# A change to a kernel

A Trainium2 kernel in raw Bass. Each change is traced through the code before it is run; then its result is given, and at the end why.

## The inputs

From the reference program:

~~~python
D_MODEL = 2048
BATCH = 1
SEQ = 512
DEPTH = 1
CHUNK = 64
MIX_WIDTH = D_MODEL
RET_WIDTH = MIX_WIDTH // 2
LRU_WIDTH = MIX_WIDTH - RET_WIDTH
RET_HEADS = 8
RET_HEAD_DIM = RET_WIDTH // RET_HEADS
LRU_BLOCKS = 8
LRU_BLOCK_DIM = LRU_WIDTH // LRU_BLOCKS
CONV_WIDTH = 4
LRU_C = 8.0
ROPE_BASE = 10000.0
PEER_HEADS = 8
PEER_QUERY_DIM = 256
PEER_HALF = PEER_QUERY_DIM // 2
N_KEYS = 128
N_EXPERTS = N_KEYS * N_KEYS
PEER_TOPK = 16
PEER_TOKEN_BLOCK = 128
IN_COLS = 4 * RET_WIDTH + 2 * LRU_WIDTH
DN_ALPHA = (2.0 * DEPTH) ** 0.25
DN_BETA = (8.0 * DEPTH) ** -0.25
LN_EPS = 1e-5
GN_EPS = 1e-6
kernel_name = "hybrid_retention_rglru_peer_deepnorm"
~~~

The reference program's inputs, by name, type and shape:

~~~text
x: float32 [1, 512, 2048]
positions: int32 [1, 512]
w_in: float32 [1, 2048, 6144]
w_out: float32 [1, 2048, 2048]
conv_w: float32 [1, 4, 1024]
conv_b: float32 [1, 1024]
w_ra: float32 [1, 8, 128, 128]
b_ra: float32 [1, 1024]
w_ri: float32 [1, 8, 128, 128]
b_ri: float32 [1, 1024]
lru_lambda: float32 [1, 1024]
ln1_g: float32 [1, 2048]
ln1_b: float32 [1, 2048]
w_pq: float32 [1, 2048, 2048]
sub_keys: float32 [1, 8, 2, 128, 128]
peer_u: float32 [1, 16384, 2048]
peer_v: float32 [1, 16384, 2048]
ln2_g: float32 [1, 2048]
ln2_b: float32 [1, 2048]
~~~

## The kernel

This version passes the check below. Parts that the changes do not touch are left out, as marked.

~~~python
from contextlib import ExitStack
import concourse.bass as bass
from concourse import mybir
F32 = mybir.dt.float32
I32 = mybir.dt.int32
U32 = mybir.dt.uint32
ALU = mybir.AluOpType
ACT = mybir.ActivationFunctionType
AX = mybir.AxisListType
P = 128
SEQ = 512
D = 2048
TT = SEQ // P
KT = D // P
HEADS = 8
CHUNK = 64
K = 16
NKEYS = 128
NW = 4
BANK = 512
COLS = 512
NG = 8
ALPHA = 2.0 ** 0.25
LN_EPS = 1e-5
GN_EPS = 1e-6
LRU_C = 8.0
NEG = -3.0e38
ROUND = 1.5 * 2.0 ** 23
U_VG, U_LRU, U_QK, U_OUT, U_PQ, U_END = 0, 16, 32, 48, 64, 80
def two_pi_parts():
    import math
    parts, rest = [], 2 * math.pi
    for n in range(4):
        step = 2.0 ** (-9 - 12 * n)
        part = float(int(rest / step)) * step if n < 3 else rest
        parts.append(part)
        rest -= part
    return parts
def build(nc, x_tok, x_t, positions, w_units, gate_w, chan, sub_t, ln1_t, ln_rows, peer_u, peer_v,
          ident_c, decay_c, freq_c, iota_c, out):
    ctx = ExitStack()
    with ctx:
        def sb(name, shape, dt=F32):
            return ctx.enter_context(nc.sbuf_tensor(name, shape, dt))
        def sem(name):
            return ctx.enter_context(nc.semaphore(name))
        big = sb("big", [P, KT * SEQ + 2 * NKEYS])
        vg = sb("vg", [P, TT, D])
        ring = sb("ring", [P, NG, D])
        h_tok = sb("h_tok", [P, TT, D])
        rows = sb("rows", [P, 2, D])
        work = sb("work", [P, 10 * BANK])
        mid = sb("mid", [P, 4 * BANK])
        ident = sb("ident", [P, P])
        iota = sb("iota", [P, K])
        chan_sb = sb("chan_sb", [P, 8, HEADS])
        c8 = sb("c8", [P, HEADS])
        small = sb("small", [P, 128])
        topk = sb("topk", [P, 200])
        gates = sb("gates", [P, 2, K])
        eidx = sb("eidx", [P, 2, K], U32)
        freq = sb("freq", [P, 1])
        ln1_col = sb("ln1_col", [P, 2, KT])
        xT = big[:, 0:KT * SEQ].rearrange("p (k t) -> p k t", k=KT)
        keys = big[:, :].rearrange("p (g n) -> p g n", n=2 * NKEYS)
        keys_by_unit = big[:, 0:KT * SEQ].rearrange("p (t m n) -> p t m n", t=TT, n=NKEYS)
        hT = vg[:, :, :].rearrange("p t d -> p (t d)").rearrange("p (k t) -> p k t", k=KT)
        mixT = ring[:, 0:4, :].rearrange("p s d -> p (s d)").rearrange("p (k t) -> p k t", k=KT)
        wslot = [ring[:, NG - NW + s, :] for s in range(NW)]
# ... lines 70 to 77 left out
        probs = work[:, 6 * BANK:10 * BANK].rearrange("p (i t) -> p i t", i=TT)
        normed = mid[:, 2 * BANK:3 * BANK].rearrange("p (c e) -> p c e", c=TT)
        qpT = [w[0], w[1]]
        diag = work[:, 0:4 * BANK].rearrange("p (j t) -> p j t", j=K)
        y_out = work[:, 4 * BANK:8 * BANK]
        s_cp, s_low = work[:, 4096:4352], work[:, 4352:4480]
        cand, cand_low = work[:, 4480:4736], work[:, 4736:4992]
        pick = mid[:, 0:256].rearrange("p (k j) -> p k j", j=K)
        pick2 = mid[:, 256:512].rearrange("p (k j) -> p k j", j=K)
        alpha_id = mid[:, 512:640]
        act_u = mid[:, 640:656]
        act_g = mid[:, 656:672]
        wgt = mid[:, 672:688]
        v1, v2 = topk[:, 0:16], topk[:, 16:32]
        i1, i2, ci = topk[:, 32:48].bitcast(U32), topk[:, 48:64].bitcast(U32), topk[:, 64:80].bitcast(U32)
        i1f, i2f = topk[:, 80:96], topk[:, 96:112]
        vs = topk[:, 112:128]
        c1, c2 = topk[:, 128:144].bitcast(U32), topk[:, 144:160].bitcast(U32)
        cf, e1 = topk[:, 160:176], topk[:, 176:192]
        ssum, rsum = topk[:, 192:193], topk[:, 193:194]
        stats = small[:, 0:96].rearrange("p (t c s) -> p t c s", t=TT, c=4)
        mv = small[:, 96:104].rearrange("p (t s) -> p t s", t=TT)
        sd, rstd = small[:, 104:108], small[:, 108:112]
# ... lines 101 to 103 left out
        psum = ctx.enter_context(nc.psum_tensor("psum", [P, 8, BANK], F32))
        def bank(n):
            return psum[:, n, :]
        x_landed = [sem(f"x_landed{n}") for n in range(4)]
        w_landed = [sem(f"w_landed{n}") for n in range(NW)]
        consts_landed = sem("consts_landed")
# ... lines 110 to 113 left out
        rows2_landed = sem("rows2_landed")
        sub_landed = sem("sub_landed")
        units_done = sem("units_done")
# ... lines 117 to 133 left out
        var_ready = sem("var_ready")
        sd_ready = sem("sd_ready")
# ... lines 136 to 140 left out
        ln1_normed = sem("ln1_normed")
        h_tr = sem("h_tr")
        h_copied = sem("h_copied")
        h_ready = sem("h_ready")
        qp_copied = sem("qp_copied")
        key_mm = sem("key_mm")
        keys_copied = sem("keys_copied")
        picked = sem("picked")
        exp_in = sem("exp_in")
        exp_out = sem("exp_out")
        g_landed = [sem(f"g_landed{n}") for n in range(NG)]
        slot_seen_free = sem("slot_seen_free")
        u_used = sem("u_used")
        v_used = sem("v_used")
        gelu_out = sem("gelu_out")
        diag_ready = sem("diag_ready")
        acc_read = sem("acc_read")
        y_ready = sem("y_ready")
        y_stored = sem("y_stored")
        y_free = sem("y_free")
        out_v = out.rearrange("b (t p) d -> (b t) p d", p=P)
        block = ctx.enter_context(nc.Block())
        @block.sync
        def _(sp):
            for s in range(NW):
                sp.dma_start(xT[:, 4 * s:4 * s + 4, :], x_t[s]).then_inc(x_landed[s], 16)
                sp.dma_start(wslot[s], w_units[s]).then_inc(w_landed[s], 16)
            with sp.Fori(1, U_END // NW) as r:
                for s in range(NW):
                    sp.wait_ge(units_done, NW * r + s + 1 - NW)
                    sp.dma_start(wslot[s], w_units[NW * r + s]).then_inc(w_landed[s], 16)
            sp.sem_inc(y_free, 1)
            with sp.Fori(0, TT) as t:
                sp.wait_ge(y_ready, t + 1)
                sp.dma_start(out_v[t], y_out).then_inc(y_stored, 16)
                sp.wait_ge(y_stored, 16 * (t + 1))
                sp.sem_inc(y_free, 1)
        @block.scalar
        def _(act):
            act.dma_start(chan_sb[:, :, :], chan).then_inc(consts_landed, 16)
            act.dma_start(freq[:, :], freq_c).then_inc(consts_landed, 16)
            act.dma_start(pos_i, positions.partition_broadcast(P)).then_inc(consts_landed, 16)
            act.dma_start(ident[:, :], ident_c).then_inc(consts_landed, 16)
            act.dma_start(iota[:, :], iota_c).then_inc(consts_landed, 16)
            act.dma_start(ln1_col[:, :, :], ln1_t).then_inc(consts_landed, 16)
            act.dma_start(decay, decay_c).then_inc(decay_landed, 16)
            act.dma_start(h_tok[:, :, :], x_tok).then_inc(tok_landed, 16)
            act.wait_ge(lam_ready, 1)
            act.activation(lam[2], lam[1], ACT.Exp, scale=-1.0).then_inc(lam_ready, 1)
# ... lines 190 to 230 left out
            def peer_q(n, p):
                act.wait_ge(units_done, U_PQ + n + 1)
                if not isinstance(n, int) or n >= 2:
                    act.wait_ge(key_mm, n - 1)
                act.activation(qpT[p], bank(p), ACT.Copy).then_inc(qp_copied, 1)
            def peer_s(n, p):
                act.wait_ge(key_mm, n + 1)
                act.activation(keys_by_unit[:, :, bass.ds(n, 1), :].rearrange("p t a n -> p t (a n)"),
                               bank(2 + p).rearrange("p (t n) -> p t n", t=TT),
                               ACT.Copy).then_inc(keys_copied, 1)
# ... lines 241 to 246 left out
                    peer_q(4 * r + m, m % 2)
                    peer_s(4 * r + m - 1, (m - 1) % 2)
            peer_s(15, 1)
            act.wait_ge(h_ready, 1)
            act.dma_start(rows[:, :, :], ln_rows[2:4].partition_broadcast(P)).then_inc(rows2_landed, 16)
            def softmax(g):
                act.wait_ge(exp_in, g + 1)
                act.activation(e1, cf, ACT.Exp, accum_out=ssum).then_inc(exp_out, 1)
            softmax(0)
            with act.Fori(0, TT) as t:
                with act.Fori(0, HEADS) as h:
                    act.wait_ge(u_used, (t * HEADS + h) * K + K)
                    act.activation(act_g, act_u, ACT.Gelu_apprx_tanh).then_inc(gelu_out, 1)
                    softmax(t * HEADS + h + 1)
                act.wait_ge(var_ready, HEADS + 2 + t)
                act.activation(sd[:, 0:1], sd[:, 0:1], ACT.Sqrt).then_inc(sd_ready, 1)
        @block.gpsimd
        def _(pool):
            for p in range(2):
                pool.dma_start(wgate[:, p, :, :], gate_w[p]).then_inc(gate_landed[p], 16)
            with pool.Fori(1, HEADS // 2) as r:
                for p in range(2):
                    pool.wait_ge(gates_mm, 2 * r + p - 1)
                    pool.dma_start(wgate[:, p, :, :], gate_w[2 * r + p]).then_inc(gate_landed[p], 16)
            def gather(slot, table, par, j):
                pool.sem_inc(slot_seen_free, 1)
                pool.indirect_dma_start(ring[:, slot, :], None, table,
                                        bass.IndirectOffsetOnAxis(eidx[:, par, j:j + 1], 0)
                                        ).then_inc(g_landed[slot], 16)
            with pool.Fori(0, TT * HEADS // 2) as r:
                for par in range(2):
                    g = 2 * r + par
                    pool.wait_ge(picked, g + 1)
                    for j in range(K):
                        s = j % NG
                        if j < NG:
                            pool.wait_ge(v_used, K * g + j + NG + 1)
                        else:
                            pool.wait_ge(u_used, K * g + j - NG + 1)
                        gather(s, peer_u, par, j)
                    for j in range(K):
                        s = j % NG
                        if j < NG:
                            pool.wait_ge(u_used, K * g + j + NG + 1)
                        else:
                            pool.wait_ge(v_used, K * g + K + j - NG + 1)
                        gather(s, peer_v, par, j)
        @block.vector
        def _(dve):
            dve.wait_ge(consts_landed, 16 * 6)
            lam_in = chan_sb[:, 7, :]
            dve.scalar_tensor_tensor(out=lam[1], in0=lam_in, scalar=-1.0, in1=lam_in, op0=ALU.mult, op1=ALU.max).then_inc(lam_ready, 1)
            dve.wait_ge(lam_ready, 2)
# ... lines 300 to 349 left out
            def conv(g, p):
                dve.wait_ge(units_done, U_LRU + 2 * g + 1)
                src = bank(4 * p)
                def tap(n):
                    return chan_sb[:, n, bass.ds(g, 1)]
                dve.tensor_scalar(xc[p], src, tap(3), tap(4), ALU.mult, ALU.add)
                for back in range(1, 4):
                    dve.drain()
                    last = dve.scalar_tensor_tensor(out=xc[p][:, back:SEQ], in0=src[:, 0:SEQ - back],
                                                    scalar=tap(3 - back), in1=xc[p][:, back:SEQ],
                                                    op0=ALU.mult, op1=ALU.add)
                last.then_inc(conv_done, 1)
# ... lines 362 to 389 left out
            def rotate(src, dst, done):
                dve.tensor_tensor(rot[0], src, cosT, ALU.mult)
                dve.tensor_tensor(rot[1][0:64], src[64:128], sinT[64:128], ALU.mult)
                dve.tensor_tensor(rot[1][64:128], src[0:64], sinT[0:64], ALU.mult)
                dve.drain()
                dve.tensor_tensor(dst, rot[0], rot[1], ALU.add).then_inc(done, 1)
                dve.drain()
            def rotate_q(h, p):
                dve.wait_ge(units_done, U_QK + 2 * h + 1)
                rotate(bank(p), qT[p], rot_q)
            def rotate_k(h, p):
                dve.wait_ge(units_done, U_QK + 2 * h + 2)
                rotate(bank(2 + p), kT[p], rot_k)
            def mask(h):
                for i in range(TT):
                    n = SEQ - P * i
                    dve.wait_ge(scores_mm, TT * h + i + 1)
                    dve.tensor_tensor(probs[:, i, 0:n], bank(4 + i % 2)[:, 0:n],
                                      decay[:, bass.ds(h, 1), 0:n].rearrange("p a t -> p (a t)"),
                                      ALU.mult).then_inc(masked, 1)
# ... lines 410 to 465 left out
            for t in range(TT):
                dve.tensor_scalar(h_tok[:, t, :], h_tok[:, t, :], mv[:, t, 0:1], rstd[:, t:t + 1],
                                  ALU.subtract, ALU.mult).then_inc(ln1_normed, 1)
            dve.wait_ge(rows_landed, 16)
            dve.wait_ge(h_tr, KT)
            for t in range(TT):
                dve.drain()
                dve.tensor_tensor(h_tok[:, t, :], h_tok[:, t, :], rows[:, 0, :], ALU.mult)
                dve.drain()
                last = dve.tensor_tensor(h_tok[:, t, :], h_tok[:, t, :], rows[:, 1, :], ALU.add)
            last.then_inc(h_ready, 1)
            def top16(vals, idx, src, low):
                dve.max(vals[:, 0:8], src)
                dve.drain()
                dve.max_index(idx[:, 0:8], vals[:, 0:8], src)
                dve.match_replace(low, vals[:, 0:8], src, NEG)
                dve.drain()
                dve.max(vals[:, 8:16], low)
                dve.drain()
                dve.max_index(idx[:, 8:16], vals[:, 8:16], low)
                dve.drain()
            def over_j(ap):
                return ap.rearrange("p (k a) -> p k a", a=1).broadcast_to([P, K, K])
            def over_k(ap):
                return ap.rearrange("p (a j) -> p a j", a=1).broadcast_to([P, K, K])
            def choose(g, par):
                dve.drain()
                dve.tensor_copy(s_cp, keys[:, bass.ds(g, 1), :].rearrange("p a n -> p (a n)"))
                dve.drain()
                top16(v1, i1, s_cp[:, 0:NKEYS], s_low)
                top16(v2, i2, s_cp[:, NKEYS:2 * NKEYS], s_low)
                dve.tensor_tensor(cand.rearrange("p (k j) -> p k j", j=K), over_j(v1), over_k(v2), ALU.add)
                dve.tensor_copy(i1f, i1)
                dve.tensor_copy(i2f, i2)
                dve.drain()
                top16(vs, ci, cand, cand_low)
                dve.tensor_scalar(c1, ci, 4, None, ALU.logical_shift_right)
                dve.tensor_scalar(c2, ci, 15, None, ALU.bitwise_and)
                dve.drain()
                dve.tensor_copy(cf, c1)
                dve.drain()
                dve.tensor_tensor(pick, over_j(cf), over_k(iota[:, :]), ALU.is_equal)
                dve.drain()
                dve.tensor_tensor(pick2, pick, over_k(i1f), ALU.mult)
                dve.drain()
                dve.tensor_reduce(e1, pick2, AX.X, ALU.add)
                dve.tensor_copy(cf, c2)
                dve.drain()
                dve.tensor_tensor(pick, over_j(cf), over_k(iota[:, :]), ALU.is_equal)
                dve.drain()
                dve.tensor_tensor(pick2, pick, over_k(i2f), ALU.mult)
                dve.drain()
                dve.tensor_reduce(cf, pick2, AX.X, ALU.add)
                dve.drain()
                dve.scalar_tensor_tensor(out=eidx[:, par, :], in0=e1, scalar=float(NKEYS), in1=cf,
                                         op0=ALU.mult, op1=ALU.add).then_inc(picked, 1)
                dve.drain()
                dve.tensor_scalar(cf, vs, vs[:, 0:1], None, ALU.subtract).then_inc(exp_in, 1)
                dve.wait_ge(exp_out, g + 1)
                dve.reciprocal(rsum, ssum)
                dve.drain()
                dve.tensor_scalar(gates[:, par, :], e1, rsum, None, ALU.mult)
                dve.drain()
            dve.wait_ge(keys_copied, 2 * HEADS)
            dve.tensor_scalar(alpha_id, ident[:, :], ALPHA, None, ALU.mult)
            dve.memset(keys[:, TT * HEADS, :], 0.0)
            dve.drain().then_inc(acc_read, 1)
            choose(0, 0)
            dve.wait_ge(rows2_landed, 16)
            with dve.Fori(0, TT) as t:
                with dve.Fori(0, HEADS // 2) as hp:
                    for par in range(2):
                        g = t * HEADS + 2 * hp + par
                        row = h_tok[:, bass.ds(t, 1), :].rearrange("p a d -> p (a d)")
                        for j in range(K):
                            s = j % NG
                            dve.wait_ge(g_landed[s], 16 * (4 * g + j // NG + 1))
                            dve.scalar_tensor_tensor(out=ring[:, s, :], in0=ring[:, s, :], scalar=1.0,
                                                     in1=row, op0=ALU.mult, op1=ALU.mult,
                                                     accum_out=act_u[:, j:j + 1]).then_inc(u_used, 1)
                        dve.wait_ge(gelu_out, g + 1)
                        dve.tensor_tensor(wgt, act_g, gates[:, par, :], ALU.mult)
                        dve.drain()
                        dve.wait_ge(v_used, K * g + K)
                        dve.tensor_tensor(diag, ident[:, :].rearrange("p (a t) -> p a t", a=1).broadcast_to([P, K, P]),
                                          wgt.rearrange("p (j a) -> p j a", a=1).broadcast_to([P, K, P]),
                                          ALU.mult).then_inc(diag_ready, 1)
                        choose(g + 1, 1 - par)
                dve.wait_ge(v_used, K * HEADS * (t + 1) + K)
                for c in range(4):
                    dve.bn_stats(stats[:, 0, c, :], bank(c))
                dve.drain()
                dve.bn_aggr(mv[:, 0, :], stats[:, 0, :, :])
                dve.drain()
                dve.tensor_scalar(sd[:, 0:1], mv[:, 0, 1:2], LN_EPS, None, ALU.add).then_inc(var_ready, 1)
                dve.wait_ge(sd_ready, HEADS + 2 + t)
                dve.reciprocal(rstd[:, 0:1], sd[:, 0:1])
                dve.drain()
                dve.wait_ge(y_free, t + 1)
                dve.tensor_scalar(y_out, psum[:, 0:4, :].rearrange("p a n -> p (a n)"), mv[:, 0, 0:1],
                                  rstd[:, 0:1], ALU.subtract, ALU.mult).then_inc(acc_read, 1)
                dve.drain()
                dve.tensor_tensor(y_out, y_out, rows[:, 0, :], ALU.mult)
                dve.drain()
                dve.tensor_tensor(y_out, y_out, rows[:, 1, :], ALU.add).then_inc(y_ready, 1)
        @block.tensor
        def _(pe):
            def stationary_unit(dst, slot, source, wait=None):
                wt = wslot[slot].rearrange("p (k n) -> p k n", n=P)
                for k in range(KT):
                    if wait is not None:
                        pe.wait_ge(wait, k + 1)
                    mm = pe.matmul(dst, wt[:, k, :], source[:, k, :], start=(k == 0), stop=(k == KT - 1))
                mm.then_inc(units_done, 1)
# ... lines 580 to 602 left out
            def lru_gates(g, p):
                pe.wait_ge(gate_landed[p], 8 * (g - p) + 16)
                pe.wait_ge(conv_done, g + 1)
                pe.matmul(bank(4 * p + 2), wgate[:, p, 0, :], xc[p], start=True, stop=True)
                pe.matmul(bank(4 * p + 3), wgate[:, p, 1, :], xc[p], start=True, stop=True).then_inc(gates_mm, 1)
            def lru_block(g, p, first):
                pe.wait_ge(w_landed[2 * p], 16 * (U_LRU // 4) + 8 * (g - p) + 16)
                if not first:
                    pe.wait_ge(lru_done, g - 1)
                stationary_unit(bank(4 * p), 2 * p, xT)
            def lru_block_gr(g, p):
                pe.wait_ge(w_landed[2 * p + 1], 16 * (U_LRU // 4) + 8 * (g - p) + 16)
                stationary_unit(bank(4 * p + 1), 2 * p + 1, xT)
# ... lines 616 to 628 left out
            def head_q(h, p, first):
                pe.wait_ge(w_landed[2 * p], 16 * (U_QK // 4) + 8 * (h - p) + 16)
                if not first:
                    pe.wait_ge(rot_q, h - 1)
                stationary_unit(bank(p), 2 * p, xT)
            def head_k(h, p, first):
                pe.wait_ge(w_landed[2 * p + 1], 16 * (U_QK // 4) + 8 * (h - p) + 16)
                if not first:
                    pe.wait_ge(rot_k, h - 1)
                stationary_unit(bank(2 + p), 2 * p + 1, xT)
            def scores(h, p, first=False):
                pe.wait_ge(rot_q, h + 1)
                pe.wait_ge(rot_k, h + 1)
                for i in range(TT):
                    if not (first and i < 2):
                        pe.wait_ge(masked, TT * h + i - 1)
                    pe.matmul(bank(4 + i % 2)[:, 0:SEQ - P * i], kT[p][:, P * i:P * i + P],
                              qT[p][:, P * i:SEQ], start=True, stop=True).then_inc(scores_mm, 1)
            def outputs(h, p):
                pe.wait_ge(masked, TT * (h + 1))
                for c in range(TT):
                    for i in range(c + 1):
                        mm = pe.matmul(bank(6 + p)[:, P * c:P * c + P], probs[:, i, P * (c - i):P * (c - i + 1)],
                                       vg[:, i, bass.ds(P * h, P)], start=(i == 0), stop=(i == c))
                mm.then_inc(o_mm, 1)
# ... lines 654 to 669 left out
            def turn_retention(q):
                if q != 2:
                    return
                for h in range(HEADS):
                    pe.wait_ge(ret_done, h + 1)
                    if h >= 3:
                        pe.wait_ge(ret_copied, h - 2)
                    for t in range(TT):
                        mm = pe.transpose(bank(4 + h % 3)[:, P * t:P * t + P],
                                          vg[:, t, 1024 + P * h:1024 + P * h + P], ident[:, :])
                    mm.then_inc(ret_tr, 1)
                pe.wait_ge(ret_copied, HEADS)
# ... lines 682 to 695 left out
            def queries(n, p, slot, r, first):
                pe.wait_ge(w_landed[slot], 16 * (U_PQ // 4 + r + 1))
                if not first:
                    pe.wait_ge(qp_copied, n - 1)
                stationary_unit(bank(p), slot, hT)
            def key_scores(n, p, first):
                pe.wait_ge(qp_copied, n + 1)
                if not first:
                    pe.wait_ge(keys_copied, n - 1)
                for t in range(TT):
                    mm = pe.matmul(bank(2 + p)[:, P * t:P * t + P], qpT[p][:, P * t:P * t + P],
                                   sub_sb[:, bass.ds(n, 1), :].rearrange("p a k -> p (a k)"),
                                   start=True, stop=True)
                mm.then_inc(key_mm, 1)
# ... lines 710 to 717 left out
                    queries(n, m % 2, m, r, False)
                    key_scores(n - 1, (m - 1) % 2, False)
            key_scores(15, 1, False)
            pe.sem_inc(v_used, K)
            with pe.Fori(0, TT) as t:
                pe.wait_ge(acc_read, t + 1)
                for c in range(4):
                    pe.matmul(bank(c), alpha_id, h_tok[:, bass.ds(t, 1), c * BANK:(c + 1) * BANK
                                                       ].rearrange("p a d -> p (a d)"),
                              start=True, stop=False, skip_group_check=True)
                with pe.Fori(0, HEADS) as h:
                    g = t * HEADS + h
                    pe.wait_ge(diag_ready, g + 1)
                    for j in range(K):
                        s = j % NG
                        pe.wait_ge(g_landed[s], 16 * (4 * g + 2 + j // NG + 1))
                        for c in range(4):
                            mm = pe.matmul(bank(c), diag[:, j, :], ring[:, s, c * BANK:(c + 1) * BANK],
                                           start=False, stop=True, skip_group_check=True)
                        mm.then_inc(v_used, 1)
_OUT_SHAPE = (1, SEQ, D)
def _constants():
    import numpy as np
    half = P // 2
    freq = (10000.0 ** (-(np.arange(half, dtype=np.float32)) / np.float32(half))).astype(np.float32)
    m = np.arange(P)[:, None]
    c = np.arange(SEQ)[None, :]
    same, later = c // CHUNK == m // CHUNK, c // CHUNK > m // CHUNK
    gap = np.where(same, np.abs(c - m), c - m).astype(np.float64)
    decay = np.zeros((P, HEADS, SEQ), np.float32)
    for h in range(HEADS):
        gamma = 1.0 - 2.0 ** (-5.0 - h)
        decay[:, h, :] = np.where(same | later, gamma ** np.maximum(gap, 0.0), 0.0) * P ** -0.5
    return {
        "ident_c": np.eye(P, dtype=np.float32),
        "decay_c": decay,
        "freq_c": np.concatenate([freq, freq])[:, None],
        "iota_c": np.tile(np.arange(K, dtype=np.float32), (P, 1)),
    }
def _stationary(wt, columns):
    return wt[:, columns].reshape(KT, P, -1, P).transpose(2, 1, 0, 3).reshape(-1, P, KT * P)
def _moving(wt, order):
    t = wt.reshape(KT, P, -1, COLS)[order]
    return t.reshape(4, 4, P, -1, COLS).transpose(3, 0, 2, 1, 4).reshape(-1, P, 4 * COLS)
def kernel(x, positions, w_in, w_out, conv_w, conv_b, w_ra, b_ra, w_ri, b_ri, lru_lambda,
# ... lines 763 to 767 left out
    def turns(a, b):
        return np.concatenate([np.r_[s + P * n:s + P * n + P] for n in range(HEADS) for s in (a, b)])
    natural = list(range(KT))
# ... lines 771 to 778 left out
        np.asarray(a)[0] for a in (conv_b, b_ra, b_ri, lru_lambda)]
    arrays = {
        "x_tok": np.ascontiguousarray(x.reshape(TT, P, D).transpose(1, 0, 2)),
        "x_t": np.ascontiguousarray(x.T.reshape(4, 4, P, SEQ).transpose(0, 2, 1, 3)),
        "positions": np.ascontiguousarray(positions),
        "w_units": np.ascontiguousarray(units),
        "gate_w": np.ascontiguousarray(np.stack([np.asarray(w_ra)[0], np.asarray(w_ri)[0]], 1)
                                       .transpose(0, 2, 1, 3)),
        "chan": np.ascontiguousarray(np.stack(per_channel).reshape(8, HEADS, P).transpose(2, 0, 1)),
        "sub_t": np.ascontiguousarray(np.asarray(sub_keys)[0].reshape(KT, NKEYS, P).transpose(2, 0, 1)),
# ... lines 789 to 796 left out
    aps = {n: nc.dram_tensor(n, a.shape, mybir.dt.from_np(a.dtype), kind="ExternalInput").ap()
           for n, a in arrays.items()}
    out = nc.dram_tensor("out", _OUT_SHAPE, F32, kind="ExternalOutput").ap()
    build(nc, out=out, **aps)
# ... lines 801 to 803 left out
~~~

## The check

Each version is built for the chip and then run in the instruction-level simulator with its race detector on. The run must end, and the outputs must be finite and agree with the reference within bounds. A version can fail by a data race, a semaphore race, a deadlock, NaN or inf, wrong values, a read of memory that it has not written, or a refusal by the build. The simulator fills memory that was never written with NaN and refuses most reads of bytes that still belong to an earlier tile. The race detector takes semaphore waits and drains, with what follows from them, as order. Queue order serves between TensorE's matmuls and transposes, except in the row-tile case below; on another engine it does not order a compute instruction's write after an earlier compute instruction's read, whatever the distance. It also counts as data races, when nothing orders them, two engines on one PSUM bank and 32-partition quadrant, reads included; two matmuls from different row tiles of one tiling mode into one bank and quadrant; and two Pool instructions in which different Q7 cores both read or both write the same 16 partitions, the cores being counted from each operand's start partition. A wait on an engine's compute instruction covers its earlier compute instructions. Most reads of SBUF or PSUM bytes last written under another tensor's name are refused, padding included.

## Change 1, to the kernel above

~~~diff
--- before.py
+++ after.py
@@ -20,13 +20,18 @@
 BANK = 512
 COLS = 512
 NG = 8
+NG1 = 4
+EXPERTS = NKEYS * NKEYS
+CHUNKS = EXPERTS // COLS
+DENSE = TT - 1
 ALPHA = 2.0 ** 0.25
 LN_EPS = 1e-5
 GN_EPS = 1e-6
 LRU_C = 8.0
 NEG = -3.0e38
 ROUND = 1.5 * 2.0 ** 23
-U_VG, U_LRU, U_QK, U_OUT, U_PQ, U_END = 0, 16, 32, 48, 64, 80
+U_VG, U_LRU, U_QK, U_OUT, U_PQ, U_PEER = 0, 16, 32, 48, 64, 80
+U_END = U_PEER + NW * CHUNKS
 def two_pi_parts():
     import math
     parts, rest = [], 2 * math.pi
@@ -36,8 +41,8 @@
         parts.append(part)
         rest -= part
     return parts
-def build(nc, x_tok, x_t, positions, w_units, gate_w, chan, sub_t, ln1_t, ln_rows, peer_u, peer_v,
-          ident_c, decay_c, freq_c, iota_c, out):
+def build(nc, x_tok, x_t, positions, w_units, u_units, gate_w, chan, sub_t, ln1_t, ln_rows, peer_u, peer_v,
+          ident_c, decay_c, freq_c, iota_c, base_c, out):
     ctx = ExitStack()
     with ctx:
         def sb(name, shape, dt=F32):
@@ -57,9 +62,8 @@
         c8 = sb("c8", [P, HEADS])
         small = sb("small", [P, 128])
         topk = sb("topk", [P, 200])
-        gates = sb("gates", [P, 2, K])
-        eidx = sb("eidx", [P, 2, K], U32)
         freq = sb("freq", [P, 1])
+        base = sb("base", [P, TT * HEADS + 1])
         ln1_col = sb("ln1_col", [P, 2, KT])
         xT = big[:, 0:KT * SEQ].rearrange("p (k t) -> p k t", k=KT)
         keys = big[:, :].rearrange("p (g n) -> p g n", n=2 * NKEYS)
@@ -78,16 +82,21 @@
         probs = work[:, 6 * BANK:10 * BANK].rearrange("p (i t) -> p i t", i=TT)
         normed = mid[:, 2 * BANK:3 * BANK].rearrange("p (c e) -> p c e", c=TT)
         qpT = [w[0], w[1]]
-        diag = work[:, 0:4 * BANK].rearrange("p (j t) -> p j t", j=K)
-        y_out = work[:, 4 * BANK:8 * BANK]
-        s_cp, s_low = work[:, 4096:4352], work[:, 4352:4480]
-        cand, cand_low = work[:, 4480:4736], work[:, 4736:4992]
+        score_st = work[:, 0:3072].rearrange("p (b t e) -> p b t e", b=2, t=DENSE)
+        s_cp, s_low = work[:, 3072:3328], work[:, 3328:3456]
+        cand, cand_low = work[:, 3456:3712], work[:, 3712:3968]
+        eidx = work[:, 3968:4496].bitcast(U32)
+        vidx = work[:, 4496:5024].bitcast(U32)
+        gates = mid[:, 768:1296]
+        acc0 = rows[:, 0, :]
+        rows2 = vg[:, 0:2, :]
         pick = mid[:, 0:256].rearrange("p (k j) -> p k j", j=K)
         pick2 = mid[:, 256:512].rearrange("p (k j) -> p k j", j=K)
-        alpha_id = mid[:, 512:640]
-        act_u = mid[:, 640:656]
-        act_g = mid[:, 656:672]
-        wgt = mid[:, 672:688]
+        act_u = mid[:, 512:544].rearrange("p (b j) -> p b j", b=2)
+        act_g = mid[:, 544:560]
+        wgt = mid[:, 560:576]
+        eidx_st = mid[:, 576:608].bitcast(U32).rearrange("p (b j) -> p b j", b=2)
+        vidx_st = mid[:, 608:640].bitcast(U32).rearrange("p (b j) -> p b j", b=2)
         v1, v2 = topk[:, 0:16], topk[:, 16:32]
         i1, i2, ci = topk[:, 32:48].bitcast(U32), topk[:, 48:64].bitcast(U32), topk[:, 64:80].bitcast(U32)
         i1f, i2f = topk[:, 80:96], topk[:, 96:112]
@@ -141,11 +150,9 @@
         ln1_normed = sem("ln1_normed")
         h_tr = sem("h_tr")
         h_copied = sem("h_copied")
-        h_ready = sem("h_ready")
         qp_copied = sem("qp_copied")
         key_mm = sem("key_mm")
         keys_copied = sem("keys_copied")
-        picked = sem("picked")
         exp_in = sem("exp_in")
         exp_out = sem("exp_out")
         g_landed = [sem(f"g_landed{n}") for n in range(NG)]
@@ -153,11 +160,16 @@
         u_used = sem("u_used")
         v_used = sem("v_used")
         gelu_out = sem("gelu_out")
-        diag_ready = sem("diag_ready")
-        acc_read = sem("acc_read")
+        score_bank_done = sem("score_bank_done")
+        score_copied = sem("score_copied")
+        score_stored = [sem("score_stored0"), sem("score_stored1")]
+        staged = sem("staged")
+        val_landed = [sem("val_landed0"), sem("val_landed1")]
+        wgt_ready = sem("wgt_ready")
         y_ready = sem("y_ready")
         y_stored = sem("y_stored")
-        y_free = sem("y_free")
+        products = nc.dram_tensor("products", (DENSE * P * EXPERTS, 1), F32, kind="Internal").ap()
+        products_v = products.rearrange("(t p e) a -> p t (e a)", t=DENSE, e=EXPERTS)
         out_v = out.rearrange("b (t p) d -> (b t) p d", p=P)
         block = ctx.enter_context(nc.Block())
         @block.sync
@@ -165,16 +177,21 @@
             for s in range(NW):
                 sp.dma_start(xT[:, 4 * s:4 * s + 4, :], x_t[s]).then_inc(x_landed[s], 16)
                 sp.dma_start(wslot[s], w_units[s]).then_inc(w_landed[s], 16)
-            with sp.Fori(1, U_END // NW) as r:
+            with sp.Fori(1, U_PEER // NW) as r:
                 for s in range(NW):
                     sp.wait_ge(units_done, NW * r + s + 1 - NW)
                     sp.dma_start(wslot[s], w_units[NW * r + s]).then_inc(w_landed[s], 16)
-            sp.sem_inc(y_free, 1)
-            with sp.Fori(0, TT) as t:
+            with sp.Fori(0, CHUNKS) as c:
+                for s in range(NW):
+                    sp.wait_ge(units_done, U_PEER + NW * c + s + 1 - NW)
+                    sp.dma_start(wslot[s], u_units[NW * c + s]).then_inc(w_landed[s], 16)
+            sp.wait_ge(y_ready, 1)
+            sp.dma_start(out_v[0], acc0).then_inc(y_stored, 16)
+            with sp.Fori(1, TT) as t:
                 sp.wait_ge(y_ready, t + 1)
-                sp.dma_start(out_v[t], y_out).then_inc(y_stored, 16)
-                sp.wait_ge(y_stored, 16 * (t + 1))
-                sp.sem_inc(y_free, 1)
+                sp.dma_start(out_v[t], h_tok[:, bass.ds(t, 1), :].rearrange("p a d -> p (a d)")
+                             ).then_inc(y_stored, 16)
+            sp.wait_ge(y_stored, 16 * TT)
         @block.scalar
         def _(act):
             act.dma_start(chan_sb[:, :, :], chan).then_inc(consts_landed, 16)
@@ -183,6 +200,7 @@
             act.dma_start(ident[:, :], ident_c).then_inc(consts_landed, 16)
             act.dma_start(iota[:, :], iota_c).then_inc(consts_landed, 16)
             act.dma_start(ln1_col[:, :, :], ln1_t).then_inc(consts_landed, 16)
+            act.dma_start(base[:, :], base_c).then_inc(consts_landed, 16)
             act.dma_start(decay, decay_c).then_inc(decay_landed, 16)
             act.dma_start(h_tok[:, :, :], x_tok).then_inc(tok_landed, 16)
             act.wait_ge(lam_ready, 1)
@@ -247,19 +265,47 @@
                     peer_q(4 * r + m, m % 2)
                     peer_s(4 * r + m - 1, (m - 1) % 2)
             peer_s(15, 1)
-            act.wait_ge(h_ready, 1)
-            act.dma_start(rows[:, :, :], ln_rows[2:4].partition_broadcast(P)).then_inc(rows2_landed, 16)
             def softmax(g):
                 act.wait_ge(exp_in, g + 1)
                 act.activation(e1, cf, ACT.Exp, accum_out=ssum).then_inc(exp_out, 1)
+            def chunk(c, b, first):
+                if not first:
+                    act.wait_ge(score_stored[b], 8 * (c - b))
+                for t in range(DENSE):
+                    act.wait_ge(score_bank_done, DENSE * c + t + 1)
+                    act.activation(score_st[:, b, t, :], bank(DENSE * b + t), ACT.Copy).then_inc(score_copied, 1)
+                act.wait_ge(score_copied, DENSE * (c + 1) + 2 * DENSE)
+                act.dma_start(products_v[:, :, bass.ds(c * COLS, COLS)], score_st[:, b, :, :]
+                              ).then_inc(score_stored[b], 16)
+            def sparse_group(h, first):
+                act.wait_ge(u_used, h * K + K)
+                act.activation(act_g, act_u[:, 0, :], ACT.Gelu_apprx_tanh).then_inc(gelu_out, 1)
+                softmax(4 * h + 1)
+                chunk(4 * h, 0, first)
+                chunk(4 * h + 1, 1, first)
+                for n in (2, 3, 4):
+                    softmax(4 * h + n)
+                chunk(4 * h + 2, 0, False)
+                chunk(4 * h + 3, 1, False)
+            act.sem_inc(score_copied, 2 * DENSE)
             softmax(0)
-            with act.Fori(0, TT) as t:
-                with act.Fori(0, HEADS) as h:
-                    act.wait_ge(u_used, (t * HEADS + h) * K + K)
-                    act.activation(act_g, act_u, ACT.Gelu_apprx_tanh).then_inc(gelu_out, 1)
-                    softmax(t * HEADS + h + 1)
+            sparse_group(0, True)
+            with act.Fori(1, HEADS) as h:
+                sparse_group(h, False)
+            act.wait_ge(units_done, U_END)
+            act.dma_start(rows2, ln_rows[2:4].partition_broadcast(P)).then_inc(rows2_landed, 16)
+            def ln2_sd(t):
                 act.wait_ge(var_ready, HEADS + 2 + t)
                 act.activation(sd[:, 0:1], sd[:, 0:1], ACT.Sqrt).then_inc(sd_ready, 1)
+            ln2_sd(0)
+            with act.Fori(1, TT) as t:
+                with act.Fori(0, HEADS // 2) as hp:
+                    for par in range(2):
+                        g = HEADS * t + 2 * hp + par
+                        act.wait_ge(val_landed[par], 16 * K * (4 * (t - 1) + hp + 1))
+                        act.wait_ge(wgt_ready, g)
+                        act.activation(act_g, act_u[:, par, :], ACT.Gelu_apprx_tanh).then_inc(gelu_out, 1)
+                ln2_sd(t)
         @block.gpsimd
         def _(pool):
             for p in range(2):
@@ -268,32 +314,40 @@
                 for p in range(2):
                     pool.wait_ge(gates_mm, 2 * r + p - 1)
                     pool.dma_start(wgate[:, p, :, :], gate_w[2 * r + p]).then_inc(gate_landed[p], 16)
-            def gather(slot, table, par, j):
+            def gather(dst, table, idx, landed):
                 pool.sem_inc(slot_seen_free, 1)
-                pool.indirect_dma_start(ring[:, slot, :], None, table,
-                                        bass.IndirectOffsetOnAxis(eidx[:, par, j:j + 1], 0)
-                                        ).then_inc(g_landed[slot], 16)
-            with pool.Fori(0, TT * HEADS // 2) as r:
+                pool.indirect_dma_start(dst, None, table, bass.IndirectOffsetOnAxis(idx, 0)
+                                        ).then_inc(landed, 16)
+            with pool.Fori(0, HEADS) as g:
+                pool.wait_ge(staged, g + 1)
+                for j in range(K):
+                    s = j % NG1
+                    if j >= NG1:
+                        pool.wait_ge(u_used, K * g + j - NG1 + 1)
+                    gather(ring[:, s, :], peer_u, eidx_st[:, 0, j:j + 1], g_landed[s])
+                for j in range(K):
+                    s = j % NG1
+                    if j < NG1:
+                        pool.wait_ge(u_used, K * g + K - NG1 + j + 1)
+                    else:
+                        pool.wait_ge(v_used, K * g + j - NG1 + 1)
+                    gather(ring[:, s, :], peer_v, eidx_st[:, 0, j:j + 1], g_landed[s])
+            for b in range(2):
+                pool.wait_ge(score_stored[b], 16 * CHUNKS // 2)
+            pool.wait_ge(units_done, U_END)
+            with pool.Fori(HEADS // 2, TT * HEADS // 2) as r:
                 for par in range(2):
                     g = 2 * r + par
-                    pool.wait_ge(picked, g + 1)
+                    pool.wait_ge(staged, g + 1)
+                    for j in range(K):
+                        gather(act_u[:, par, j:j + 1], products, vidx_st[:, par, j:j + 1], val_landed[par])
                     for j in range(K):
                         s = j % NG
-                        if j < NG:
-                            pool.wait_ge(v_used, K * g + j + NG + 1)
-                        else:
-                            pool.wait_ge(u_used, K * g + j - NG + 1)
-                        gather(s, peer_u, par, j)
-                    for j in range(K):
-                        s = j % NG
-                        if j < NG:
-                            pool.wait_ge(u_used, K * g + j + NG + 1)
-                        else:
-                            pool.wait_ge(v_used, K * g + K + j - NG + 1)
-                        gather(s, peer_v, par, j)
+                        pool.wait_ge(v_used, K * g + j - NG + 1)
+                        gather(ring[:, s, :], peer_v, eidx_st[:, par, j:j + 1], g_landed[s])
         @block.vector
         def _(dve):
-            dve.wait_ge(consts_landed, 16 * 6)
+            dve.wait_ge(consts_landed, 16 * 7)
             lam_in = chan_sb[:, 7, :]
             dve.scalar_tensor_tensor(out=lam[1], in0=lam_in, scalar=-1.0, in1=lam_in, op0=ALU.mult, op1=ALU.max).then_inc(lam_ready, 1)
             dve.wait_ge(lam_ready, 2)
@@ -472,8 +526,8 @@
                 dve.drain()
                 dve.tensor_tensor(h_tok[:, t, :], h_tok[:, t, :], rows[:, 0, :], ALU.mult)
                 dve.drain()
-                last = dve.tensor_tensor(h_tok[:, t, :], h_tok[:, t, :], rows[:, 1, :], ALU.add)
-            last.then_inc(h_ready, 1)
+                dve.tensor_tensor(h_tok[:, t, :], h_tok[:, t, :], rows[:, 1, :], ALU.add)
+            dve.drain()
             def top16(vals, idx, src, low):
                 dve.max(vals[:, 0:8], src)
                 dve.drain()
@@ -488,8 +542,7 @@
                 return ap.rearrange("p (k a) -> p k a", a=1).broadcast_to([P, K, K])
             def over_k(ap):
                 return ap.rearrange("p (a j) -> p a j", a=1).broadcast_to([P, K, K])
-            def choose(g, par):
-                dve.drain()
+            def choose(g):
                 dve.tensor_copy(s_cp, keys[:, bass.ds(g, 1), :].rearrange("p a n -> p (a n)"))
                 dve.drain()
                 top16(v1, i1, s_cp[:, 0:NKEYS], s_low)
@@ -517,57 +570,85 @@
                 dve.drain()
                 dve.tensor_reduce(cf, pick2, AX.X, ALU.add)
                 dve.drain()
-                dve.scalar_tensor_tensor(out=eidx[:, par, :], in0=e1, scalar=float(NKEYS), in1=cf,
-                                         op0=ALU.mult, op1=ALU.add).then_inc(picked, 1)
+                span = bass.ds(g * K, K)
+                dve.scalar_tensor_tensor(out=e1, in0=e1, scalar=float(NKEYS), in1=cf, op0=ALU.mult,
+                                         op1=ALU.add)
+                dve.drain()
+                dve.tensor_copy(eidx[:, span], e1)
+                dve.tensor_scalar(vidx[:, span], e1, base[:, bass.ds(g, 1)], None, ALU.add)
                 dve.drain()
                 dve.tensor_scalar(cf, vs, vs[:, 0:1], None, ALU.subtract).then_inc(exp_in, 1)
                 dve.wait_ge(exp_out, g + 1)
                 dve.reciprocal(rsum, ssum)
                 dve.drain()
-                dve.tensor_scalar(gates[:, par, :], e1, rsum, None, ALU.mult)
+                dve.tensor_scalar(gates[:, span], e1, rsum, None, ALU.mult)
                 dve.drain()
             dve.wait_ge(keys_copied, 2 * HEADS)
-            dve.tensor_scalar(alpha_id, ident[:, :], ALPHA, None, ALU.mult)
             dve.memset(keys[:, TT * HEADS, :], 0.0)
-            dve.drain().then_inc(acc_read, 1)
-            choose(0, 0)
+            dve.drain()
+            choose(0)
+            dve.tensor_scalar(acc0, h_tok[:, 0, :], ALPHA, None, ALU.mult)
+            dve.drain()
+            def stage(g, par):
+                dve.tensor_copy(vidx_st[:, par, :], vidx[:, bass.ds(g * K, K)])
+                dve.tensor_copy(eidx_st[:, par, :], eidx[:, bass.ds(g * K, K)])
+                dve.drain().then_inc(staged, 1)
+            def weigh(g):
+                dve.wait_ge(gelu_out, g + 1)
+                dve.tensor_tensor(wgt, act_g, gates[:, bass.ds(g * K, K)], ALU.mult).then_inc(wgt_ready, 1)
+                dve.wait_ge(wgt_ready, g + 1)
+            def add_rows(g, acc, slots, landed):
+                for j in range(K):
+                    s = j % slots
+                    dve.wait_ge(g_landed[s], landed(s, j // slots))
+                    if j:
+                        dve.wait_ge(v_used, K * g + j)
+                    dve.scalar_tensor_tensor(out=acc, in0=ring[:, s, :], scalar=wgt[:, j:j + 1], in1=acc,
+                                             op0=ALU.mult, op1=ALU.add).then_inc(v_used, 1)
+                dve.wait_ge(v_used, K * g + K)
+            def second_ln(t, acc):
+                for c in range(4):
+                    dve.bn_stats(stats[:, 0, c, :], acc[:, c * BANK:(c + 1) * BANK])
+                dve.drain()
+                dve.bn_aggr(mv[:, 0, :], stats[:, 0, :, :])
+                dve.drain()
+                dve.tensor_scalar(sd[:, 0:1], mv[:, 0, 1:2], LN_EPS, None, ALU.add).then_inc(var_ready, 1)
+                dve.wait_ge(sd_ready, HEADS + 2 + t)
+                dve.reciprocal(rstd[:, 0:1], sd[:, 0:1])
+                dve.drain()
+                dve.tensor_scalar(acc, acc, mv[:, 0, 0:1], rstd[:, 0:1], ALU.subtract, ALU.mult)
+                dve.drain()
+                dve.tensor_tensor(acc, acc, rows2[:, 0, :], ALU.mult)
+                dve.drain()
+                dve.tensor_tensor(acc, acc, rows2[:, 1, :], ALU.add).then_inc(y_ready, 1)
+            with dve.Fori(0, HEADS) as g:
+                stage(g, 0)
+                for j in range(K):
+                    s = j % NG1
+                    dve.wait_ge(g_landed[s], 16 * (8 * g + j // NG1 + 1))
+                    dve.scalar_tensor_tensor(out=ring[:, s, :], in0=ring[:, s, :], scalar=1.0,
+                                             in1=h_tok[:, 0, :], op0=ALU.mult, op1=ALU.mult,
+                                             accum_out=act_u[:, 0, j:j + 1]).then_inc(u_used, 1)
+                choose(4 * g + 1)
+                weigh(g)
+                add_rows(g, acc0, NG1, lambda s, n: 16 * (8 * g + 4 + n + 1))
+                for n in (2, 3, 4):
+                    choose(4 * g + n)
+            stage(HEADS, 0)
             dve.wait_ge(rows2_landed, 16)
-            with dve.Fori(0, TT) as t:
+            second_ln(0, acc0)
+            with dve.Fori(1, TT) as t:
+                acc = h_tok[:, bass.ds(t, 1), :].rearrange("p a d -> p (a d)")
+                dve.tensor_scalar(acc, acc, ALPHA, None, ALU.mult)
+                dve.drain()
                 with dve.Fori(0, HEADS // 2) as hp:
                     for par in range(2):
                         g = t * HEADS + 2 * hp + par
-                        row = h_tok[:, bass.ds(t, 1), :].rearrange("p a d -> p (a d)")
-                        for j in range(K):
-                            s = j % NG
-                            dve.wait_ge(g_landed[s], 16 * (4 * g + j // NG + 1))
-                            dve.scalar_tensor_tensor(out=ring[:, s, :], in0=ring[:, s, :], scalar=1.0,
-                                                     in1=row, op0=ALU.mult, op1=ALU.mult,
-                                                     accum_out=act_u[:, j:j + 1]).then_inc(u_used, 1)
-                        dve.wait_ge(gelu_out, g + 1)
-                        dve.tensor_tensor(wgt, act_g, gates[:, par, :], ALU.mult)
-                        dve.drain()
-                        dve.wait_ge(v_used, K * g + K)
-                        dve.tensor_tensor(diag, ident[:, :].rearrange("p (a t) -> p a t", a=1).broadcast_to([P, K, P]),
-                                          wgt.rearrange("p (j a) -> p j a", a=1).broadcast_to([P, K, P]),
-                                          ALU.mult).then_inc(diag_ready, 1)
-                        choose(g + 1, 1 - par)
-                dve.wait_ge(v_used, K * HEADS * (t + 1) + K)
-                for c in range(4):
-                    dve.bn_stats(stats[:, 0, c, :], bank(c))
-                dve.drain()
-                dve.bn_aggr(mv[:, 0, :], stats[:, 0, :, :])
-                dve.drain()
-                dve.tensor_scalar(sd[:, 0:1], mv[:, 0, 1:2], LN_EPS, None, ALU.add).then_inc(var_ready, 1)
-                dve.wait_ge(sd_ready, HEADS + 2 + t)
-                dve.reciprocal(rstd[:, 0:1], sd[:, 0:1])
-                dve.drain()
-                dve.wait_ge(y_free, t + 1)
-                dve.tensor_scalar(y_out, psum[:, 0:4, :].rearrange("p a n -> p (a n)"), mv[:, 0, 0:1],
-                                  rstd[:, 0:1], ALU.subtract, ALU.mult).then_inc(acc_read, 1)
-                dve.drain()
-                dve.tensor_tensor(y_out, y_out, rows[:, 0, :], ALU.mult)
-                dve.drain()
-                dve.tensor_tensor(y_out, y_out, rows[:, 1, :], ALU.add).then_inc(y_ready, 1)
+                        stage(g + 1, 1 - par)
+                        weigh(g)
+                        add_rows(g, acc, NG, lambda s, n: (16 * 8 * HEADS if s < NG1 else 0)
+                                 + 16 * (2 * (g - HEADS) + n + 1))
+                second_ln(t, acc)
         @block.tensor
         def _(pe):
             def stationary_unit(dst, slot, source, wait=None):
@@ -718,23 +799,24 @@
                     queries(n, m % 2, m, r, False)
                     key_scores(n - 1, (m - 1) % 2, False)
             key_scores(15, 1, False)
-            pe.sem_inc(v_used, K)
-            with pe.Fori(0, TT) as t:
-                pe.wait_ge(acc_read, t + 1)
-                for c in range(4):
-                    pe.matmul(bank(c), alpha_id, h_tok[:, bass.ds(t, 1), c * BANK:(c + 1) * BANK
-                                                       ].rearrange("p a d -> p (a d)"),
-                              start=True, stop=False, skip_group_check=True)
-                with pe.Fori(0, HEADS) as h:
-                    g = t * HEADS + h
-                    pe.wait_ge(diag_ready, g + 1)
-                    for j in range(K):
-                        s = j % NG
-                        pe.wait_ge(g_landed[s], 16 * (4 * g + 2 + j // NG + 1))
-                        for c in range(4):
-                            mm = pe.matmul(bank(c), diag[:, j, :], ring[:, s, c * BANK:(c + 1) * BANK],
-                                           start=False, stop=True, skip_group_check=True)
-                        mm.then_inc(v_used, 1)
+            with pe.Fori(0, CHUNKS // 2) as r:
+                for b in range(2):
+                    c = 2 * r + b
+                    for q in range(4):
+                        pe.wait_ge(w_landed[q], 16 * (U_PEER // NW + c + 1))
+                        ut = wslot[q].rearrange("p (k n) -> p k n", n=COLS)
+                        for t in range(DENSE):
+                            if q == 0:
+                                pe.wait_ge(score_copied, DENSE * c + t + 1)
+                            for k in range(4):
+                                mm = pe.matmul(bank(DENSE * b + t), hT[:, 4 * q + k, P * (t + 1):P * (t + 2)],
+                                               ut[:, k, :], start=(q == 0 and k == 0), stop=(q == 3 and k == 3))
+                            if q == 3:
+                                mm.then_inc(score_bank_done, 1)
+                        if q < 3:
+                            mm.then_inc(units_done, 1)
+                        else:
+                            pe.drain().then_inc(units_done, 1)
 _OUT_SHAPE = (1, SEQ, D)
 def _constants():
     import numpy as np
@@ -752,6 +834,8 @@
         "ident_c": np.eye(P, dtype=np.float32),
         "decay_c": decay,
         "freq_c": np.concatenate([freq, freq])[:, None],
+        "base_c": ((np.clip(np.arange(TT * HEADS + 1) // HEADS - 1, 0, DENSE - 1) * P)[None, :]
+                   + np.arange(P)[:, None]).astype(np.float32) * EXPERTS,
         "iota_c": np.tile(np.arange(K, dtype=np.float32), (P, 1)),
     }
 def _stationary(wt, columns):
@@ -782,6 +866,7 @@
         "x_t": np.ascontiguousarray(x.T.reshape(4, 4, P, SEQ).transpose(0, 2, 1, 3)),
         "positions": np.ascontiguousarray(positions),
         "w_units": np.ascontiguousarray(units),
+        "u_units": np.ascontiguousarray(_moving(np.asarray(peer_u)[0].T, natural)),
         "gate_w": np.ascontiguousarray(np.stack([np.asarray(w_ra)[0], np.asarray(w_ri)[0]], 1)
                                        .transpose(0, 2, 1, 3)),
         "chan": np.ascontiguousarray(np.stack(per_channel).reshape(8, HEADS, P).transpose(2, 0, 1)),
~~~

### Trace

1. Hunks in order.
- Constants: `NG1=4`, `CHUNKS=32`, `DENSE=3`, `U_PEER=80`, `U_END=208`; new inputs `u_units`, `base_c`; tensor `base` [P,33].
- Views: `score_st`, `s_cp`, `cand`, `eidx`, `vidx` in `work`; `gates`, `act_u`, `eidx_st`, `vidx_st` in `mid`; `acc0` in `rows`; `rows2` in `vg`.
- Semaphores swapped; DRAM tensor `products`.
- SP: streams 128 more units into `wslot`; stores `acc0` and `h_tok`.
- ACT: `chunk`, `sparse_group`, late `rows2` load, dense gelu loop.
- Pool: sparse gathers on slots 0-3, dense gathers on slots 0-7 and `act_u`.
- DVE: `choose(g)`, `stage`, `weigh`, `add_rows`, `second_ln`.
- PE: dense scores into banks 0-5. Host: `base_c`, `u_units`.

2. Ranges. `work` is used up to 5024 of 5120. `eidx`, `vidx`, `gates` hold 528 = 33×16; `choose(32)` writes 512:528. `keys` has 8448/256 = 33 groups. The largest `vidx` is below 3·128·16384 = 6,291,456 < 2^24, exact in fp32. `base` for g=8..15 is p·16384, matching `products` index t=0 and `hT` columns `P*(t+1)`. Banks `3b+t` run 0..5. All fits.

3. Does `score_st` (work 0:3072) overwrite `qpT` early? `w` is defined in lines left out; no guess is made. The first copy waits `score_bank_done >= 1`, a matmul issued after `key_scores(15, ...)`, and the Trainium skill, "TensorE: Matmul & The Clock Gate", states that matmuls complete in program order. DVE's writes to `s_cp` follow `keys_copied >= 16`, which follows `key_mm` 16. Both are ordered.

4. PE entering the dense loop: are banks 0-3 free? `score_copied` starts at 6 through `act.sem_inc(score_copied, 2 * DENSE)`, issued after `peer_s(15, 1)`. For c=0 the waits are 1, 2, 3; for c=1 they are 4, 5, 6; all are met by that bump.
- Banks 0 and 1 were last read by `peer_q(14)` and `peer_q(15)`. `key_scores(15)` waits `qp_copied >= 16`, which covers them.
- Bank 2 was last read by `peer_s(14)`, which ACT issues after `peer_q(15)`; bank 3 by `peer_s(15, 1)`. PE's last `keys_copied` wait is in `key_scores(15)`: `n - 1` = 14, covering only `peer_s(13)`.
- The only later link is the `sem_inc`. It is not attached to an activation and no `act.drain()` precedes it. The Trainium skill, "PSUM — Partial Sum Buffer", says that a sequencer-side increment fires once earlier instructions are dispatched, not completed.
- The `w_landed[0] >= 16*21` wait comes from SP's wait on `units_done >= 77`, which is PE's own count and says nothing about ACT.
- So the matmul `bank(2)` (c=0, q=0, t=2, `start=True`) is unordered against ACT's read of bank 2 in `peer_s(14)`. In the old code this was irrelevant because PE waited `acc_read`, raised after `keys_copied >= 16`; that wait left with the removed block.
- Bank 3 at c=1: its waits are `w_landed >= 16*22` (SP on `units_done` 81..84, PE again) and `score_copied >= 4`. No ACT completion enters. The write to bank 3 is unordered against `peer_s(15)` too.
This is a write after a read on PSUM banks 2 and 3 by two engines, with no semaphore or drain between them.

5. Steady PE/ACT counts. c=2, t=0 waits 7 = 6 + first copy of chunk 0, which is bank 0. c=31, t=2 waits 96 = 6+90, the last copy of chunk 29, bank 5. ACT's store waits `3(c+1)+6`: 9 for c=0, its own three copies. `score_stored[b] >= 8*(c-b)`: c=2 gives 16, c=31 gives 240, the 15 earlier stores of b=1. Pool waits `16*32//2` = 256 each. `units_done` ends at 80+128 = 208. These agree.

6. Sparse loop, deadlock? DVE: stage, 16 u products, `choose(4g+1)`, weigh, add_rows, three chooses. ACT: gelu(h) at `u_used >= 16h+16`, `softmax(4h+1)`, two chunks, `softmax(4h+2..4)`, two chunks. Of the other engines the chunks depend on PE and SP only, and PE depends on ACT's earlier copies. `exp_in` reaches 33 at `choose(32)`, matched by `softmax(32)`. `g_landed` per slot gains 8 loads per group: u waits `16*(8g+1..4)`, v waits `16*(8g+5..8)`. Group g+1 ≤ 8 is chosen before it is staged. No cycle appears.

7. Slot reuse in the sparse loop. The first four u gathers of group g have no `v_used` wait, but `staged >= g+1` comes from `dve.drain().then_inc(staged, 1)` after add_rows(g-1). At g=0 slots 0-3 held `mixT`, whose matmuls precede `key_mm` 16, hence `keys_copied` 16, hence the stage. The v gather j=0 waits `u_used >= 16g+13`, the last user of slot 0. `eidx_st[:, 0]` is rewritten after add_rows waited all four slots to their final count. `act_u[:, 0]` is rewritten after `weigh` saw `gelu_out`; `act_g` after `u_used`, which follows `wgt_ready`. Closed by those waits.

8. Dense loop. At g=8 Pool waits `units_done >= 208`, so slots 4-7 are free of weights, and both `score_stored` at 256, so `products` is complete. v gather waits `16g+j-7`: g=8, j=0 gives 121; j=8 gives 129, DVE's first add of the group. DVE waits 1024+16 on slot 0 and 16 on slot 4 at g=8; at g=31, n=1, slot 4 waits 16·48 = 768 = 24 groups × 2 × 16. `val_landed[par]` gains 256 per group; ACT waits the full multiple. Gathers into `act_u[:, par]` for g+2 wait `staged >= g+3`, issued after `weigh(g)`. `stage(g+1, 1-par)` overwrites the indices of g-1, whose gathers landed before add_rows(g-1) and gelu(g-1) ended. `stage(32)` reads 512:528, written by `choose(32)`. Consistent.

9. `acc0` and `rows2`. `acc0` overwrites `rows[:, 0]` after the new `dve.drain()`. `rows2` overwrites `hT` bytes after `units_done >= U_END`, raised by `pe.drain()`. `second_ln(0)` waits `rows2_landed`. The next `bn_stats` and `mv` writes follow the drain after the `ALPHA` scaling. `var_ready` and `sd_ready` keep the values `HEADS+2+t` of the old code. Stores wait `y_ready`, and the last wait is 64.

10. Legality. The `products` gather moves one fp32 per partition by indirect DMA on Pool; the Trainium skill does not say that this is refused. `base[:, bass.ds(g, 1)]` as a scalar has the form of `tap` in `conv`, fp32 in SBUF, starting at partition 0 like `e1`. No printed line breaks an operand rule.

11. Weighing. Counts close, indices stay in range and no cycle shows. The one open fault is step 4: PE's first dense writes to banks 2 and 3 are ordered after `peer_s(14)` and `peer_s(15)` only by a bare `act.sem_inc`. The missing edge exists on every schedule and is met at c=0. A pass would need that increment to count as completion of ACT's earlier reads. The forecast is a data race on PSUM.

Verdict before the run: it fails with a data race (chance of passing: 27 in 100).

### Result

The version failed with a data race.

~~~text
PsumBankConflict: PSUM bank conflict (core 0): PE WRITE(psum) and the earlier Activation READ(psum) both use PSUM bank 2, partitions 0-31, and nothing orders them: the earlier instruction is Activation instruction #134 and engine PE is only synchronized with Activation instructions through #133.
Prior Instruction I-453 : ACT Activation out=[dt.float32@big_set:R[Activation_tmp_451][[8448, 128], [2048, 4], [1, 128]]] in=[dt.float32@psum_set+1024:[[4096, 128], [1, 512]], 0, 1, 0] func=ActivationFunctionType.Copy  update:S[keys_copied]++1
Current Instruction I-4032 :  PE Matmult wait:S[score_copied]>=R[PE_tmp_4029] out=[dt.float32@psum_set+1024:[[4096, 128], [1, 512]]] in=[dt.float32@ring_set+8192:[[16384, 128], [1, 512]], dt.float32@vg_set+384:[[8192, 128], [1, 128]]] start_tensor_calc=True stop_tensor_calc=False tile_size=(128, 128) tile_position=(0, 0) 
~~~

## Trying a fix

Step 4 found this fault. PE is synchronized with Activation through #133 only, and #134, the `keys_copied` copy, may still be reading bank 2 when the matmul waiting on `score_copied` writes it. PE needs `keys_copied` at 16, which also covers bank 3; a wait on PE supplies it directly.

~~~diff
--- before.py
+++ after.py
@@ -800,4 +800,5 @@
                     key_scores(n - 1, (m - 1) % 2, False)
             key_scores(15, 1, False)
+            pe.wait_ge(keys_copied, 2 * HEADS)
             with pe.Fori(0, CHUNKS // 2) as r:
                 for b in range(2):
~~~

`keys_copied` rises once per `peer_s`, to 16, on the activation itself, so the wait covers the reads of banks 2 and 3 before any dense matmul. No cycle arises: `peer_s(15, 1)` needs only `key_mm` at 16, which PE has already issued. Later rounds keep their own `score_copied` waits. The remaining risk is a second fault in the large dense path that this early stop hid, though the recounted slots and index buffers close. Chance of passing: 82 in 100.

The patched version passed the check.

The run confirms the added wait and shows no second fault in the simulator; the patched version was not run on a chip. The patch cures both banks. It orders a little more than these banks need: the first writes to banks 0 and 1, already free, also wait for `peer_s(15, 1)`, and bank 2 needs only 15. A wait for `keys_copied` at 16 on ACT before `act.sem_inc(score_copied, 2 * DENSE)` would likely serve too, but was not tried.

## Why change 1 failed

The rule is in the Trainium skill, "PSUM — Partial Sum Buffer": two engines must be kept apart per bank and quadrant, and a bare increment made by the sequencer, with no wait or drain before it, is no completion signal. Before the change, `acc_read`, raised after DVE's wait for all 16 `peer_s` copies, protected these banks. On a chip. If the two accesses overlap, that page reports a collision error and wrong read data; whether the timing reaches that is not run.

The trace in hindsight. Step 4 decided it and holds. The second place it named, bank 3 against `peer_s(15, 1)` at c=1, is not reported by the failing run; the patched version covers that read too. Step 3 made no guess at `w`, whose lines are left out; step 9 took the `var_ready` values from the old code. The pass of the patched version settles for the simulator step 10's doubt on the `products` gather. The failing run settles the doubt in step 11: the bare increment did not count as completion.

To carry over. When a change removes a wait or primes a new semaphore with a bare `sem_inc`, check each PSUM bank that the first new matmuls write against its last accesses by other engines. The order must go back, directly or through other engines, to an increment attached to that access, to a later instruction that its engine itself executes, or to a drain. A bare `sem_inc` can pass such an order on only if its engine has first waited for it or drained.
